# A change to a kernel

A Trainium2 kernel in Tile. Each change is traced through the code before it is run; then its result is given, and at the end why.

## The inputs

From the reference program:

~~~python
D_MODEL = 1024
BATCH = 1
SEQ = 512
DEPTH = 2
N_MIXERS = 2
NORM_EPS = 1e-6
D_RNN = 128 * round(4 * D_MODEL / (3 * 128))
LRU_BLOCKS = 16
LRU_BLOCK = D_RNN // LRU_BLOCKS
LRU_C = 8.0
CONV_WIDTH = 4
FOX_HEADS = 16
FOX_HEAD_DIM = D_MODEL // FOX_HEADS
QUERY_BLOCK = 128
PEER_HEADS = 8
PEER_KEYS = 128
PEER_EXPERTS = PEER_KEYS * PEER_KEYS
PEER_TOPK = 16
PEER_QDIM = 256
PEER_HALF = PEER_QDIM // 2
TOKEN_CHUNK = 128
kernel_name = 'hybrid_rglru_fox_peer_adaln'
~~~

The reference program's inputs, by name, type and shape:

~~~text
x: float32 [1, 512, 1024]
c: float32 [1, 1024]
l0_mix_norm_g: float32 [1024]
l0_mix_mod_w: float32 [1024, 3072]
l0_mix_mod_b: float32 [3072]
l0_lru_in_w: float32 [1024, 2816]
l0_lru_conv_w: float32 [4, 1408]
l0_lru_conv_b: float32 [1408]
l0_lru_ra_w: float32 [16, 88, 88]
l0_lru_ra_b: float32 [1408]
l0_lru_ri_w: float32 [16, 88, 88]
l0_lru_ri_b: float32 [1408]
l0_lru_lambda: float32 [1408]
l0_lru_out_w: float32 [1408, 1024]
l0_ffn_norm_g: float32 [1024]
l0_ffn_mod_w: float32 [1024, 3072]
l0_ffn_mod_b: float32 [3072]
l0_peer_q_w: float32 [1024, 2048]
l0_peer_subkey1: float32 [8, 128, 128]
l0_peer_subkey2: float32 [8, 128, 128]
l0_peer_u: float32 [16384, 1024]
l0_peer_v: float32 [16384, 1024]
l1_mix_norm_g: float32 [1024]
l1_mix_mod_w: float32 [1024, 3072]
l1_mix_mod_b: float32 [3072]
l1_fox_in_w: float32 [1024, 4112]
l1_fox_f_b: float32 [16]
l1_fox_q_norm_g: float32 [64]
l1_fox_k_norm_g: float32 [64]
l1_fox_out_w: float32 [1024, 1024]
l1_ffn_norm_g: float32 [1024]
l1_ffn_mod_w: float32 [1024, 3072]
l1_ffn_mod_b: float32 [3072]
l1_peer_q_w: float32 [1024, 2048]
l1_peer_subkey1: float32 [8, 128, 128]
l1_peer_subkey2: float32 [8, 128, 128]
l1_peer_u: float32 [16384, 1024]
l1_peer_v: float32 [16384, 1024]
~~~

## The kernel

This version passes the check below. Parts that the changes do not touch are left out, as marked.

~~~python
import itertools
import concourse.bass as bass
import concourse.tile as tile
from concourse import mybir
F32 = mybir.dt.float32
F32R = mybir.dt.float32r
BF = mybir.dt.bfloat16
F16 = mybir.dt.float16
I32 = mybir.dt.int32
U32 = mybir.dt.uint32
AF = mybir.ActivationFunctionType
OP = mybir.AluOpType
AX = mybir.AxisListType
PSUM = bass.MemoryType.PSUM
S = 512
D = 1024
TC = S // 128
KD = D // 128
DR = 1408
NR = DR // 128
EPS = 1e-6
FH = 16
FE = 64
NU = 2
LATE = 2
PH = 8
PK = 128
TOPK = 16
ROWN = [TOPK // (i + 1) for i in range(TOPK)]
ROWO = [sum(ROWN[:i]) for i in range(TOPK)]
NCAND = sum(ROWN)
NEG = -3.0e38
NFIRST = 68
XT = 32
EARLY = (4, 0, 0, 2, 0, 2, 2, 2)
NEARLY = sum(EARLY)
PUMP = (4.15, 1.35)
QROWS = 6
LAG = 2
AHEAD = 6
RX = 20
RS = 1.6
GP = ((54.4 + 1.3 * RX) * RS + 119.7 + 1.35 * (XT - RX)) / (NFIRST - 13)
GSCALE = 32768.0
M1 = 6
RING = 8
# ... lines 47 to 56 stand in the diff
def pool(tc, **kw):
    return tc.tile_pool(reuse_waits="tile", **kw)
def padded(pool, n, shape, dtype, **kw):
    size = 1
    for x in shape[1:]:
        size *= x
    t = pool.tile([shape[0], n + size], dtype, **kw)[:, n:]
    return t if len(shape) == 2 else t.rearrange("p (a b c) -> p a b c", b=shape[2], c=shape[3])
def bcast_rows(ap, n, length):
    return bass.AP(tensor=ap.tensor, offset=ap.offset, ap=[[0, n], [1, length]])
def setup(tc, ctx, g, x, c, out):
    nc = tc.nc
    g.tc, g.nc = tc, nc
    g.const = ctx.enter_context(pool(tc, name="const", bufs=1))
    g.hp = ctx.enter_context(pool(tc, name="hp", bufs=1))
    g.wraw = ctx.enter_context(pool(tc, name="wraw", bufs=2))
    g.wsp = ctx.enter_context(pool(tc, name="wsp", bufs=4))
    g.rows = ctx.enter_context(pool(tc, name="rows", bufs=1))
    g.small = ctx.enter_context(pool(tc, name="small", bufs=2))
    g.work = ctx.enter_context(pool(tc, name="work", bufs=2))
    g.dram = ctx.enter_context(pool(tc, name="dram", bufs=1, space=bass.MemoryType.DRAM))
    g.sc = g.const.tile([128, D], F32, name="sc")
    nc.sync.dma_start(g.sc, bcast_rows(c, 128, D))
    nc.scalar.activation(g.sc, g.sc, AF.Silu)
    xs = [g.dram.tile([S, D], F32, name=f"xs{i}") for i in range(3)]
    g.outs = [x[0], *xs, out[0]]
    g.xdram = x[0]
    ji = offsets(g, g.work)
    g.ident = g.const.tile([128, 128], F32, name="ident")
    nc.vector.tensor_scalar(g.ident, ji, 0.0, None, op0=OP.is_equal)
    g.identr = g.const.tile([128, 128], F32R, name="identr")
    nc.vector.tensor_copy(g.identr, g.ident)
    g.mhalf = g.const.tile([128, 1], F32, name="mhalf")
    nc.vector.memset(g.mhalf, -0.5)
    g.spare = g.const.tile([128, 48], F32, name="spare")
    g.order = range(TC)
    g.nw = None
def offsets(g, pool):
    ji = pool.tile([128, 128], I32, name="ji", tag="ji", bufs=1)
    g.nc.gpsimd.iota(ji, pattern=[[1, 128]], base=0, channel_multiplier=-1)
    return ji
def load_x(g, queue):
    for _ in x_loads(g, queue):
        pass
    g.nguard = pool(g.tc, name="nw", bufs=TC, side="right")
    g.nw = g.nguard.__enter__()
    g.rown = {}
def x_loads(g, queue):
    g.xguard = pool(g.tc, name="xp", bufs=1, side="right")
    xp = g.xguard.__enter__()
    g.X = []
    g.xnext = g.outs.pop(0)
    for t in range(TC):
        xt = xp.tile([128, D], F32, name=f"x{t}")
        queue.dma_start(xt, g.xdram[t * 128:(t + 1) * 128, :])
        g.X.append(xt)
        yield
def store_x(g, t, half=None):
    ds = slice(0, D) if half is None else slice(half * 512, half * 512 + 512)
    g.tc.keep_in_program_order(g.nc.scalar.dma_start(g.xnext[t * 128:(t + 1) * 128, ds], g.X[t][:, ds]))
def drop_x(g):
    if g.nw:
        g.nguard.__exit__(None, None, None)
        g.nw = None
    g.xguard.__exit__(None, None, None)
    g.xdram = g.xnext
class Stream:
    def __init__(self, g, items, ahead=3):
        self.g, self.ahead = g, ahead
        self.blocks = [(i, b) for i in items for b in range(i[2])]
        self.raw, self.parts = None, []
        self.n = self.loads = 0
        self.third = None
        self.on_pool = False
        self.next = None
        self.spare = None
        self.hold = None
        self.pin = lambda x: x
        self.folded = None
    def fetch(self):
        (src, shape, n), b = next(x for x in self.blocks[len(self.parts):] if x[1] == 0)
        self.loads += 1
        raw, bufs = self.g.wraw, 2
        if self.third and self.loads % 3 == 0:
            raw, bufs = self.third[self.loads // 3 % len(self.third)], 1
        self.next = raw.tile([128, n, *shape], F32, name="wraw", tag="wraw", bufs=bufs)
        self.g.nc.sync.dma_start(self.next, src)
    def fill(self, last):
        g, nc = self.g, self.g.nc
        last = min(last, len(self.blocks) - 1)
        while len(self.parts) <= last:
            (src, shape, n), b = self.blocks[len(self.parts)]
            if b == 0:
                if self.next is None:
                    self.fetch()
                self.raw, self.next = self.next, None
            raw = self.raw[:, b]
            sp = self.spare or g.wsp
            hi = sp.tile([128, *shape], F32R, name="whi", tag="whi")
            if src is self.folded:
                self.pin(nc.scalar.activation(hi, raw, AF.Copy))
                c = slice(32, 32 + FH)
                self.pin(nc.vector.tensor_sub(hi[:, :, c], raw[:, :, c], hi[:, :, :FH]))
                self.parts.append((hi,))
                continue
            lo = sp.tile([128, *shape], F32R, name="wlo", tag="wlo")
            self.pin(nc.scalar.activation(hi, raw, AF.Copy))
            if self.hold is None:
                self.pin((nc.gpsimd if self.on_pool else nc.vector).tensor_sub(lo, raw, hi))
            else:
                self.hold.append((lo, raw, hi))
            self.parts.append((hi, lo))
# ... lines 169 to 177 left out
def mod_gen(g, pool, mwT, sub, rows, bufs=2, pin=True, queue=None, ring=None, unit=1.2):
# ... lines 179 to 186 left out
    for k, r in enumerate(rows):
# ... lines 188 to 192 left out
        if KD <= r < 2 * KD:
            nc.vector.tensor_scalar(dot, dot, sub.b[:, r:r + 1], 1.0, op0=OP.add, op1=OP.add)
# ... lines 195 to 197 left out
        if k + bufs < len(rows):
            got.append(load(rows[k + bufs]))
        yield unit
def mod_pool(g, pool, mwT, sub, rows, bufs):
    nc = g.nc
    V, A, P = nc.vector, nc.scalar, nc.gpsimd
    pin = g.tc.keep_in_program_order
    if any(KD <= r < 2 * KD for r in rows):
        bg = pool.tile([128, KD], F32, name="mbg", tag="mbg", bufs=1)
        V.scalar_tensor_tensor(bg, sub.b[:, KD:2 * KD], 1.0, sub.g, op0=OP.add, op1=OP.mult)
    def summed(r, wf):
        dot = pool.tile([128, 1], F32, name="qdot", tag="qdot", bufs=4)
        pin(A.activation(wf, wf, AF.Copy, accum_out=dot))
# ... lines 211 to 221 left out
    for k, r in enumerate(rows):
        wf = got.pop(0)
        pin(P.tensor_tensor(wf, wf, g.sc, op=OP.mult))
        late.append((r, wf))
        if len(late) > LAG:
            summed(*late.pop(0))
        if k + bufs - LAG < len(rows):
            got.append(load(rows[k + bufs - LAG]))
# ... lines 230 to 237 left out
    line = g.dram.tile([KD, 128], F32, name="line", tag="line", bufs=2)
    ps = psum.tile([128, S], F32, name="pacc", tag="acc")
# ... lines 240 to 244 left out
def natural(g, psum, h, tokens, out, half, tag="tp", bufs=1):
    ps = psum.tile([128, 4, 128], F32, name="nat", tag=tag, bufs=bufs)
    for k in range(4):
        for i, part in enumerate(h):
# ... lines 249 to 251 left out
def split(g, hi, lo, raw, eng=None):
    g.nc.scalar.activation(hi, raw, AF.Copy)
    (eng or g.nc.vector).tensor_sub(lo, raw, hi)
def norm_first(g, mwT, sub):
    tc, nc = g.tc, g.nc
    V, A, T = nc.vector, nc.scalar, nc.tensor
# ... lines 258 to 262 left out
    with pool(tc, name="mw0", bufs=10) as mw, pool(tc, name="nw", bufs=2) as nw, \
# ... lines 264 to 287 left out
        V.scalar_tensor_tensor(bg, sub.b[:, KD:2 * KD], 1.0, sub.g, op0=OP.add, op1=OP.mult)
# ... lines 289 to 308 left out
        for t in g.order:
# ... lines 310 to 312 left out
            if t < 2:
                columns.append(dot((0, KD + 1)[t]))
        columns.pop(0)()
        w, ps, hold = [], [], []
        def high(b):
            g.stream.spare, g.stream.hold, g.stream.pin = nw if b < 2 else None, hold, pin
            w.append(g.stream.take(0))
            g.stream.spare, g.stream.hold, g.stream.pin = None, None, lambda x: x
        def products(s):
            for b in range(min(s + 1, m)):
                if s == b:
                    ps.append(g.lps.tile([128, S], F32, name="pacc", tag="acc"))
# ... lines 325 to 333 left out
        for k in range(KD):
# ... lines 335 to 339 left out
            if k + 1 < KD:
                if k:
                    columns.append(dot(KD + k + 1))
                columns.append(dot(k + 1))
# ... lines 344 to 355 left out
def normed_rows(g, nw, t, bufs=3):
    nc = g.nc
    V, A = nc.vector, nc.scalar
    X = g.X[t]
    xn = nw.tile([128, D], F32, name="xn", tag="xn", bufs=bufs)
    ss = nw.tile([128, 2], F32, name="ss", tag="ss")
    half = [slice(i * D // 2, (i + 1) * D // 2) for i in range(2)]
    for i in range(2):
        A.activation(xn[:, half[i]], X[:, half[i]], AF.Square, scale=D ** -0.5, accum_out=ss[:, i:i + 1])
    ms = nw.tile([128, 1], F32, name="ms", tag="ms")
    V.tensor_scalar(ms, ss[:, 0:1], ss[:, 1:2], EPS, op0=OP.add, op1=OP.add)
# ... lines 367 to 371 left out
def squares(g, t, i):
    if t not in g.rown:
        g.rown[t] = [g.nw.tile([128, n], F32, name=name, tag=name)
                     for n, name in ((D, "xn"), (2, "ss"), (1, "ms"), (1, "rs"))]
    xn, ss = g.rown[t][:2]
    half = slice(i * D // 2, (i + 1) * D // 2)
    g.tc.keep_in_program_order(g.nc.scalar.activation(xn[:, half], g.X[t][:, half], AF.Square, scale=D ** -0.5,
                                                      accum_out=ss[:, i:i + 1]))
def root(g, t):
    _, ss, ms, rs = g.rown[t]
    pin = g.tc.keep_in_program_order
    pin(g.nc.vector.tensor_scalar(ms, ss[:, 0:1], ss[:, 1:2], EPS, op0=OP.add, op1=OP.add))
# ... lines 384 to 389 left out
def norm(g, cols, ffn):
    tc, nc = g.tc, g.nc
    V, A, T = nc.vector, nc.scalar, nc.tensor
# ... lines 393 to 395 left out
    with pool(tc, name="hw", bufs=2) as nw, pool(tc, name="nps1", bufs=1, space=PSUM) as psum:
# ... lines 397 to 412 left out
        with pool(tc, name="nps0", bufs=1, space=PSUM) as psum0:
# ... lines 414 to 420 left out
            for i in range(int(ffn), 2):
                squares(g, last, i)
            root(g, last)
# ... lines 424 to 443 left out
def proj_early(g, psum, h, m, n=S, between=None):
# ... lines 445 to 447 left out
    ps = [psum.tile([128, S], F32, name="pacc", tag="acc")[:, :n] for _ in range(m)]
# ... lines 449 to 457 left out
def proj_t(g, psum, h, n=S, bank=None, pin=lambda x: x):
    nc = g.nc
    whi, wlo = g.stream.take()
    hhi, hlo = h
    ps = (psum.tile([128, S], F32, name="pacc", tag="acc") if bank is None else bank)[:, :n]
# ... lines 463 to 475 left out
def out_plan(src, nk):
    plan = []
    for half in range(2):
        k = 0
        while k < nk:
            n = 2 if k + 4 <= nk else 1
            m = min(2, nk - k)
            plan.append((src[half][:, k:k + n * m, :], (m, 512), n))
            k += n * m
    return plan
def out_proj(g, psum, y, nk, grow, bg, third):
    T = g.nc.tensor
    yhi, ylo = y
    load_x(g, g.nc.gpsimd)
    for half in range(2):
# ... lines 491 to 493 left out
        held = 2 + half
# ... lines 495 to 509 left out
        for t in range(TC):
# ... lines 511 to 515 left out
            if not half:
                squares(g, t, 0)
                bg.pump(1.2)
            elif t < TC - 1:
                if t:
                    scaled(g, t - 1)
                squares(g, t, 1)
                root(g, t)
# ... lines 524 to 531 left out
    def tile(self, *a, **k):
        self.n += 1
        return self.pools[(self.n - 1) % len(self.pools)].tile(*a, **k)
# ... lines 535 to 559 left out
def lru(g, h, head, conv, bias, lam, during, grow_fn, after):
    tc, nc = g.tc, g.nc
    V, A = nc.vector, nc.scalar
    with pool(tc, name="lruy", bufs=1) as ly:
# ... lines 564 to 566 left out
        with pool(tc, name="lru", bufs=1) as lp, pool(tc, name="lruw", bufs=2) as lw:
# ... lines 568 to 581 left out
            V.tensor_scalar(den, th, 3.0, None, op0=OP.add)
            V.reciprocal(den, den)
            V.tensor_scalar(u, th, -1.0, 1.0, op0=OP.mult, op1=OP.add)
# ... lines 585 to 594 left out
            with pool(tc, name="lps2", bufs=2, space=PSUM) as psum2:
# ... lines 596 to 599 left out
                def gates(chunks):
                    sg, T, m = {}, {}, {}
                    for o in chunks:
                        gh, gl = g.stream.take()
                        ins = [i for i in (o - 1, o, o + 1) if 0 <= i < NR]
                        for w in range(2):
# ... lines 606 to 611 left out
                            sg[o, w] = lw.tile([128, S], F32, name=f"sg{w}", tag=f"sg{w}")
                            A.activation(sg[o, w], ps, AF.Tanh, scale=0.5, bias=gb[:, w, o:o + 1])
                    for o in chunks:
                        r = sg[o, 0]
# ... lines 616 to 618 left out
                    for o in chunks:
                        m[o] = lw.tile([128, S], F32, name="m", tag="m")
                        tc.keep_in_program_order(A.activation(m[o], T[o], AF.Sqrt, scale=0.25))
                    for o in chunks:
                        a, i_ = sg[o, 0], sg[o, 1]
                        V.scalar_tensor_tensor(m[o], a, 1.0, m[o], op0=OP.add, op1=OP.mult)
                        V.scalar_tensor_tensor(i_, i_, 1.0, xc[o], op0=OP.add, op1=OP.mult)
                        V.tensor_mul(m[o], m[o], i_)
                        hs = T[o]
                        V.tensor_tensor_scan(hs, a, m[o], 0.0, op0=OP.mult, op1=OP.add)
                        V.tensor_mul(hs, hs, ge[o])
                        split(g, yhi[:, o, :], ylo[:, o, :], hs)
                for j in range(NR):
# ... lines 632 to 637 left out
                    for k in (2, 1, 0):
                        V.scalar_tensor_tensor(xc[j], xp[:, k:k + S], cv[:, j, k:k + 1], xc[j],
                                               op0=OP.mult, op1=OP.add)
                    xh[j] = lw.tile([128, S], F32R, name="xh", tag="xh", bufs=4)
                    xl[j] = lw.tile([128, S], F32R, name="xl", tag="xl", bufs=4)
                    split(g, xh[j], xl[j], xc[j])
# ... lines 644 to 657 left out
def finish_mixer(g, y, nk, grow, after):
    with pool(g.tc, name="ysp", bufs=1) as yp, pool(g.tc, name="mw", bufs=2) as mw, \
# ... lines 660 to 663 left out
        for k in range(nk):
            split(g, yhi[:, k, :], ylo[:, k, :], y[:, k, :])
        out_proj(g, psum, (yhi, ylo), nk, grow, Background(*after(mw)), mw)
def atanh2(g, out, u, u2):
    V = g.nc.vector
    V.tensor_mul(u2, u, u)
    n = 8
    V.tensor_scalar(out, u2, 2.0 / (2 * n + 1), 2.0 / (2 * n - 1), op0=OP.mult, op1=OP.add)
    for k in range(n - 2, -1, -1):
        V.tensor_mul(out, out, u2)
        V.tensor_scalar(out, out, 2.0 / (2 * k + 1), None, op0=OP.add)
# ... lines 675 to 687 left out
def peer_plan(q_w, sk, uT, v):
# ... lines 689 to 696 left out
    for k in range(-AHEAD // 2, PK // 2):
        if k >= 0:
            plan.append(down[k])
        if k + AHEAD // 2 < PK // 2 and not stored(k + AHEAD // 2):
            plan.append(up[k + AHEAD // 2])
    return plan
def peer(g, norm_fn, u, v, grow_fn, query_rows, nq, last_rows, nd, cost):
    tc, nc = g.tc, g.nc
    V, A, T = nc.vector, nc.scalar, nc.tensor
# ... lines 706 to 711 left out
    with pool(tc, name="pk", bufs=1) as pk:
# ... lines 713 to 724 left out
        def first_up(psum, c, ps=None):
            ps = proj_t(g, psum, h, NX) if ps is None else ps
            at = pa.tile([128, NX], F32, name="at", tag="at", bufs=4)
# ... lines 728 to 731 left out
        for i, c in enumerate(ups_after(0)):
            if i == 2:
                done.append(proj_t(g, None, h, NX, bank))
# ... lines 735 to 762 left out
        def search(hd):
# ... lines 764 to 767 left out
            for i in range(8):
                n = ROWN[i]
                V.tensor_tensor(cand[:, :, ROWO[i]:ROWO[i] + n], v2[:, :, 0:n],
                                v1[:, :, i:i + 1].to_broadcast([128, TC, n]), op=OP.add)
            V.tensor_tensor(cand[:, :, ROWO[8]:NCAND], v1[:, :, 8:16],
                            v2[:, :, 0:1].to_broadcast([128, TC, 8]), op=OP.add)
            for t in range(TC):
                top16(top[:, t, hd, :], pos[:, t, hd, :], cand[:, t, :], NCAND)
        def queries(pw, psum, banks):
# ... lines 777 to 780 left out
            def scores(hd, w, qh, ql, skh, skl):
# ... lines 782 to 787 left out
                turned.append((hd, w, sc))
# ... lines 789 to 800 left out
            for hd in range(PH):
                for w in range(2):
# ... lines 803 to 812 left out
                    todo.append([hd, w, qh, ql])
# ... lines 814 to 833 left out
        def fold(x, n, last):
            while n > 2:
                V.tensor_tensor(x[:, 0:n // 2, :], x[:, 0:n:2, :], x[:, 1:n:2, :], op=OP.add)
                n //= 2
            a, b = (x[:, i, :].rearrange("p (h k) -> p h k", h=PH) for i in range(2))
            V.tensor_tensor(last, a, b, op=OP.add)
        def route_half(t, q):
            if q == 0:
# ... lines 842 to 848 left out
                for w, src in enumerate((d1, idxs[1][:, t])):
# ... lines 850 to 852 left out
                    env["tab"].append(x)
# ... lines 854 to 880 left out
        def weights():
# ... lines 882 to 885 left out
            V.tensor_reduce(gs, ex, axis=AX.X, op=OP.add)
            V.reciprocal(gs, gs)
        def route(t):
# ... lines 889 to 895 left out
            e.append(gt.rearrange("p a b -> p (a b)"))
            if t >= nd - 1:
                ei = (pk if t >= nd else rt).tile([128, 128], I32, name="ei", tag="ei" if t >= nd else "back")
                V.scalar_tensor_tensor(ei, e[0], float(PK), e[1], op0=OP.mult, op1=OP.add)
                e.append(ei)
            yield RS * 1.1
        def looked_up(t, pu, pw, psum):
# ... lines 903 to 912 left out
            def fetch(j):
# ... lines 914 to 926 left out
                rows.append(r)
# ... lines 928 to 958 left out
            V.reciprocal(inv[own], most[own])
# ... lines 960 to 981 left out
        def dense_gates(t, pu, pw, psum, todo):
# ... lines 983 to 989 left out
            for i, s in enumerate((e1, e2, gt)):
# ... lines 991 to 1021 left out
            for b in range(8):
# ... lines 1023 to 1039 left out
                todo.append((t * 8 + b, p2, pg))
            if t == nd - 1:
                products(*todo.pop())
        def gathered(t, out):
# ... lines 1044 to 1047 left out
                rows = env["gat"].tile([128, D], F32, name="rows", tag="gat")
# ... lines 1049 to 1058 left out
            for j in range(128):
# ... lines 1060 to 1062 left out
                if j + RING < 128:
                    ahead.append(fetch(u, j + RING))
# ... lines 1065 to 1067 left out
            for j in range(128):
# ... lines 1069 to 1074 left out
                else:
                    i = V.scalar_tensor_tensor(acc, r, w, acc, op0=OP.mult, op1=OP.add)
                tc.keep_in_program_order(i)
                yield 1.2
            out.append(acc)
# ... lines 1080 to 1092 left out
        for t in range(nd, TC):
            rest.append([])
            late.append(gathered(t, rest[-1]))
# ... lines 1096 to 1119 left out
        with pool(tc, name="vw", bufs=2) as vw, pool(tc, name="vps", bufs=2, space=PSUM) as psum:
# ... lines 1121 to 1197 left out
            for t in range(TC - 1, -1, -1):
# ... lines 1199 to 1204 left out
                for d in range(2):
# ... lines 1206 to 1209 left out
                    add = add_gated(g, t, ds, acc[t][d] if t < nd else rest[t - nd][0][:, ds], env["grow"])
                    if t:
                        add()
                        if g.outs:
                            squares(g, t, d)
                    else:
                        late.append(add)
                for d, add in enumerate(late):
                    add()
# ... lines 1219 to 1223 left out
                elif t:
                    if t < TC - 1:
                        scaled(g, t + 1)
                    root(g, t)
# ... lines 1228 to 1230 left out
def log_sigmoid(g, lp, z, n):
    V, A = g.nc.vector, g.nc.scalar
    a, b, c, d = (lp.tile([n, S], F32, name=f"ls{i}", tag=f"ls{i}") for i in range(4))
    A.activation(a, z, AF.Abs)
    A.activation(a, a, AF.Tanh, scale=0.5)
    V.tensor_scalar(b, a, 3.0, None, op0=OP.add)
    V.reciprocal(b, b)
    V.tensor_scalar(a, a, -1.0, 1.0, op0=OP.mult, op1=OP.add)
    V.tensor_mul(a, a, b)
    atanh2(g, c, a, b)
    V.tensor_scalar(d, z, 0.0, None, op0=OP.min)
# ... lines 1242 to 1249 left out
def fox(g, norm_fn, fb, qg, kg, during, grow_fn, after):
    tc, nc = g.tc, g.nc
    V, A, T = nc.vector, nc.scalar, nc.tensor
    cx = g.dram.tile([FH, 2, 4, S], F32R, name="cx")
    with pool(tc, name="foxy", bufs=1) as fy:
# ... lines 1255 to 1258 left out
        with pool(tc, name="fox", bufs=1) as fp:
# ... lines 1260 to 1262 left out
            def values(half, own, psum, ws, between=None):
                acc = {t: psum.tile([128, 512], F32, name="vacc", tag="vacc", bufs=2) for t in own}
                for i in range(KD // 2):
                    if len(ws) == i:
                        ws.append(g.stream.take(0))
# ... lines 1268 to 1280 left out
            for _ in steps:
                pass
            qgc = fp.tile([128, 1], F32, name="qgc")
            nc.sync.dma_start(qgc, qg)
            kgc = fp.tile([128, 1], F32, name="kgc")
            nc.sync.dma_start(kgc, kg)
            V.tensor_scalar(qgc, qgc, FE ** -0.5, None, op0=OP.mult)
            fbc = fp.tile([FH, 1], F32, name="fbc")
            nc.sync.dma_start(fbc, fb)
            sel = fp.tile([128, 128 + NU * 4 - 2], F32, name="sel")
            V.memset(sel, 0.0)
            for hd in range(2):
                r = NU * 4 - 2 + hd
                V.memset(sel[hd * 64:hd * 64 + 64, r:r + 1], 1.0)
            def chosen(i, u):
                r = NU * 4 - 2 - u * 4 - i * 2
                return sel[:, r:r + 128]
            selT = fp.tile([128, 2, NU, 128], F32R, name="selT")
            mask = fp.tile([128, 128], F32, name="mask")
            V.tensor_scalar(mask, offsets(g, g.work), 0.5, -1.0e30, op0=OP.is_gt, op1=OP.mult)
            with pool(tc, name="foxf", bufs=1) as ff, \
                    pool(tc, name="fps0", bufs=1, space=PSUM) as psum:
                values(0, order[2:], psum, ws)
                ps = psum.tile([128, S], F32, name="pacc", tag="acc")
                wf, = g.stream.take()
                for k in range(KD):
                    for x in h:
                        T.matmul(ps, wf[:, k, :], x[:, k, :], start=(k == 0 and x is hhi), stop=(k == KD - 1 and x is hlo))
                z = ff.tile([FH, S], F32, name="z")
                A.activation(z, ps[32:32 + FH], AF.Copy)
                V.scalar_tensor_tensor(z, ps[:FH], fbc, z, op0=OP.add, op1=OP.add)
                lf = log_sigmoid(g, ff, z, FH)
                one = ff.tile([FH, S], F32, name="one")
                V.tensor_tensor(one, z, z, op=OP.is_equal)
                cum = ff.tile([FH, S], F32, name="cum")
                V.tensor_tensor_scan(cum, one, lf, 0.0, op0=OP.mult, op1=OP.add)
                oner = ff.tile([FH, S], F32R, name="oner")
                V.tensor_copy(oner, one)
                ch = ff.tile([FH, S], F32R, name="ch")
                cl = ff.tile([FH, S], F32R, name="cl")
                split(g, ch, cl, cum)
                nch = ff.tile([FH, S], F32R, name="nch")
                ncl = ff.tile([FH, S], F32R, name="ncl")
                V.tensor_scalar(nch, ch, -1.0, None, op0=OP.mult)
                V.tensor_scalar(ncl, cl, -1.0, None, op0=OP.mult)
                for side, rows in enumerate(((oner, oner, ch, cl), (nch, ncl, oner, oner))):
                    for i, r in enumerate(rows):
                        tc.keep_in_program_order(nc.gpsimd.dma_start(cx[:, side, i, :], r))
                for i in range(2):
                    for u in range(NU):
                        ps = psum.tile([128, 128], F32, name="selps", tag="selps", bufs=2)
                        T.transpose(ps, chosen(i, u), g.ident)
                        A.activation(selT[:, i, u, :], ps, AF.Copy)
                ws = []
                values(1, order[:2], eps, ws)
                values(1, order[2:], psum, ws)
            eguard.__exit__(None, None, None)
            with pool(tc, name="foxw", bufs=2) as fw, \
                    pool(tc, name="fps", bufs=2, space=PSUM) as psum:
                pin = tc.keep_in_program_order
                n = S // NU
                stacks, pending = {}, []
                count = {"chunk": 0, "slot": 0}
                def product(*a, **k):
                    pin(T.matmul(*a, **k))
                def soon(chunks, act, slot=0):
                    pending.append((count["chunk"] + chunks, slot, act))
                def proj(done):
                    whi, wlo = g.stream.take()
                    ps = psum.tile([128, S], F32, name="pacc", tag="acc")
                    for k in range(KD):
                        product(ps, whi[:, k, :], hhi[:, k, :], start=(k == 0), stop=False)
                        product(ps, whi[:, k, :], hlo[:, k, :], start=False, stop=False)
                        product(ps, wlo[:, k, :], hhi[:, k, :], start=False, stop=(k == KD - 1))
                        if k == KD - 1:
                            done(ps)
                        yield
                def early_gate(j):
                    def done(ps):
                        A.activation(y[:, j, :], ps, AF.Tanh, scale=0.5)
                    return proj(done)
                def late_gate(j):
                    def done(ps):
                        sg = fw.tile([128, S], F32, name="sg", tag="sq", bufs=1)
                        A.activation(sg, ps, AF.Tanh, scale=0.5)
                        soon(0, lambda: V.scalar_tensor_tensor(y[:, j, :], sg, 1.0, y[:, j, :], op0=OP.add, op1=OP.mult),
                             (j + 1) * 8 + LAGP + LAGS)
                    return proj(done)
                def pair(j, lag):
                    ss = psum.tile([128, n], F32, name="ssq", tag="n", bufs=1)
                    raw, root = [], []
                    def evicted(i, gc):
                        def done(ps):
                            sq = fw.tile([128, S], F32, name="sq", tag="sq", bufs=1)
                            A.activation(sq, ps, AF.Square)
                            raw.append(fw.tile([128, S], F32, name="raw", tag=f"raw{i}"))
                            A.activation(raw[i], ps, AF.Copy, scale=gc)
                            soon(SQL, lambda: squares(i, sq))
                        return done
                    def squares(i, sq):
                        for u in range(NU):
                            product(ss, chosen(i, u), sq[:, u * n:(u + 1) * n], start=(i == 0 and u == 0),
                                    stop=(i == 1 and u == NU - 1))
                        if i == 1:
                            V.tensor_scalar(ss, ss, 1.0 / FE, EPS, op0=OP.mult, op1=OP.add)
                            V.reciprocal(ss, ss)
                            A.activation(ss, ss, AF.Sqrt)
                            root.extend(fw.tile([128, n], F32R, name=x, tag=x, bufs=1) for x in ("rh", "rl"))
                            split(g, *root, ss)
                            soon(lag, lambda: scaled_by(0))
                            soon(lag + 2, lambda: scaled_by(1))
                            soon(lag + 2, lambda: stacked(j, raw), (j - 1) * 8)
                    def scaled_by(i):
                        b = psum.tile([128, S], F32, name="rsb", tag="n", bufs=1)
                        for u in range(NU):
                            us = slice(u * n, (u + 1) * n)
                            product(b[:, us], selT[:, i, u, :], root[0], start=True, stop=False)
                            product(b[:, us], selT[:, i, u, :], root[1], start=False, stop=True)
                        V.tensor_mul(raw[i], raw[i], b)
                    for i, gc in enumerate((qgc, kgc)):
                        yield from proj(evicted(i, gc))
                def stacked(j, raw):
                    qn, kn = raw
                    stacks[j] = []
                    for par in range(2):
                        own = slice(par * 64, par * 64 + 64)
                        oth = slice(64 - par * 64, 128 - par * 64)
                        hd = j * 2 + par
                        qs = fw.tile([128, S], F32R, name="qs", tag="qs", bufs=4)
                        qx = fw.tile([68, S], F32R, name="qx", tag="qx", bufs=4)
                        A.activation(qs[own], qn[own], AF.Copy)
                        V.tensor_sub(qs[oth], qn[own], qs[own])
                        A.activation(qx[0:64], qn[own], AF.Copy)
                        nc.gpsimd.dma_start(qx[64:68], cx[hd, 0])
                        stacks[j].append([qs, qx])
                    for par in range(2):
                        own = slice(par * 64, par * 64 + 64)
                        oth = slice(64 - par * 64, 128 - par * 64)
                        hd = j * 2 + par
                        ks = fw.tile([128, S], F32R, name="ks", tag="ks", bufs=4)
                        kx = fw.tile([68, S], F32R, name="kx", tag="kx", bufs=4)
                        A.activation(ks[own], kn[own], AF.Copy)
                        A.activation(ks[oth], kn[own], AF.Copy)
                        V.tensor_sub(kx[0:64], kn[own], ks[own])
                        nc.gpsimd.dma_start(kx[64:68], cx[hd, 1])
                        stacks[j][par] += [ks, kx]
                def fillers():
                    yield from pair(0, 12)
                    for j in range(LATE):
                        yield from early_gate(j)
                    yield from pair(1, LAGR)
                    for j in range(2, KD):
                        yield from pair(j, LAGR)
                    for j in range(LATE, KD):
                        yield from late_gate(j)
                bg = Background(*during(fw))
                fill = fillers()
                live = [True]
                def due(every=False):
                    k = 0
                    while k < len(pending):
                        c, slot, act = pending[k]
                        if count["slot"] >= slot and (every or count["chunk"] >= c):
                            pending.pop(k)
                            act()
                        else:
                            k += 1
                def step(m=1):
                    for _ in range(m):
                        if live[0]:
                            live[0] = next(fill, 0) is None
                        count["chunk"] += 1
                        due()
                class Head:
                    pass
                def scores(x, qb):
                    if qb == 0:
                        if x.par == 0:
                            x.vs = fw.tile([128, TC, 4, 64], F32R, name="vs", tag="vs")
                            x.vj = vt[:, :, x.j * 128:(x.j + 1) * 128]
                            split(g, x.vs[:, :, 0:4:3, :], x.vs[:, :, 1:3, :], x.vj.rearrange("p t (a b) -> p t a b", b=64))
                        x.pt = []
                    m = (qb + 1) * 128
                    qsl = slice(qb * 128, m)
                    qs, qx, ks, kx = stacks[x.j][x.par]
                    sc = psum.tile([128, S], F32, name="s", tag="s")
                    product(sc[:, :m], qs[:, qsl], ks[:, :m], start=True, stop=False)
                    product(sc[:, :m], qx[:, qsl], kx[:, :m], start=False, stop=True)
                    V.tensor_add(sc[:, qsl], sc[:, qsl], mask)
                    nm = fw.tile([128, 1], F32, name="nm", tag="nm", bufs=4)
                    V.tensor_reduce(nm, sc[:, :m], axis=AX.X, op=OP.max, negate=True)
                    p = fw.tile([128, S], F32, name="p", tag="p", bufs=LAGP + 2)
                    l = fw.tile([128, 1], F32, name="l", tag="l", bufs=4)
                    A.activation(p[:, :m], sc[:, :m], AF.Exp, bias=nm, accum_out=l)
                    V.reciprocal(l, l)
                    V.tensor_scalar(p[:, :m], p[:, :m], l, None, op0=OP.mult)
                    return p
                def turned(x, qb, p):
                    tp = psum.tile([128, TC, 128], F32, name="tp", tag="tp")
                    for kb in range(qb + 1):
                        pin(T.transpose(tp[:, kb, :], p[:, kb * 128:kb * 128 + 128], g.ident))
                    half = qb // 2
                    if qb == 2 * half:
                        x.pt.append([fw.tile([128, qb + 2, 256], F32R, name=f"{t}{half}", tag=f"{t}{half}", bufs=1)
                                     for t in ("pth", "ptl")])
                    pth, ptl = x.pt[half]
                    hsl = slice(qb % 2 * 128, qb % 2 * 128 + 128)
                    split(g, pth[:, :qb + 1, hsl], ptl[:, :qb + 1, hsl], tp[:, :qb + 1, :])
                def summed(x, half):
                    if half == 0:
                        x.o = psum.tile([128, S], F32, name="o", tag="o", bufs=1)
                    nk = 2 * half + 2
                    for kb in range(nk):
                        first = max(0, kb - 2 * half) * 128
                        v = x.vs[:, kb, 2 * x.par:2 * x.par + 2, :].rearrange("p a b -> p (a b)")
                        for w in x.pt[half]:
                            product(x.o[:, half * 256 + first:half * 256 + 256], v, w[:, kb, first:],
                                    start=(kb == 0 and w is x.pt[half][0]), stop=(kb == nk - 1 and w is x.pt[half][1]))
                    if half == 0:
                        return
                    own = slice(x.par * 64, x.par * 64 + 64)
                    oth = slice(64 - x.par * 64, 128 - x.par * 64)
                    yj = y[own, x.j, :].rearrange("p (a b) -> p a b", b=128)
                    to = x.vj[own] if x.j < LATE else yj
                    parts = [x.o[w].rearrange("p (a b) -> p a b", b=128) for w in (own, oth)]
                    A.activation(to, parts[1], AF.Copy)
                    V.tensor_tensor(to, parts[0], to, op=OP.add)
                    if x.j < LATE:
                        V.scalar_tensor_tensor(yj, yj, 1.0, to, op0=OP.add, op1=OP.mult)
                step(4 * KD + LATE * KD)
                heads, before = [], []
                pace = 0.0
                slots = 8 * KD
                while True:
                    i = count["slot"]
                    hd, qb = divmod(i, TC)
                    now = None
                    if i < slots:
                        x = Head()
                        x.j, x.par = divmod(hd, 2)
                        if qb == 0:
                            if x.par:
                                x.vs, x.vj = heads[-1].vs, heads[-1].vj
                            heads.append(x)
                        x = heads[-1]
                        now = (x, qb, scores(x, qb))
                    elif not pending and not live[0]:
                        break
                    pace += PACE
                    m = int(pace)
                    pace -= m
                    step(m - m // 2)
                    before.append(now)
                    was = before.pop(0) if len(before) > LAGP else None
                    if was:
                        turned(*was)
                    step(m // 2)
                    at = (i - LAGP - LAGS) % TC, (i - LAGP - LAGS) // TC
                    if at[0] in (1, 3) and 0 <= at[1] < 2 * KD:
                        summed(heads[at[1]], at[0] // 2)
                    count["slot"] += 1
                    due()
                    if i % 6 == 2:
                        bg.pump(1.2)
                    if i == slots - 8:
                        grow = grow_fn(psum)
                bg.finish()
        finish_mixer(g, y, KD, grow, after)
def model(tc, *aps):
    from contextlib import ExitStack
    a = dict(zip(NAMES, aps))
    g = Ctx()
    subs = ("l0_mix", "l0_ffn", "l1_mix", "l1_ffn")
    with ExitStack() as ctx:
        setup(tc, ctx, g, a["x"], a["c"], a["out"])
# ... lines 1556 to 1599 left out
def layouts(inp):
# ... lines 1601 to 1624 left out
    for w, name in enumerate(("l0_lru_ra_w", "l0_lru_ri_w")):
# ... lines 1626 to 1665 left out
def kernel(**inputs):
# ... lines 1667 to 1671 left out
    aps = [nc.dram_tensor(k, v.shape, mybir.dt.from_np(v.dtype), kind="ExternalInput").ap() for k, v in arrays.items()]
    aps.append(nc.dram_tensor("out_0_dram", (1, S, D), F32, kind="ExternalOutput").ap())
# ... lines 1674 to 1677 left out
~~~

## The check

Each version is built for the chip and then run in the instruction-level simulator with its race detector on. The run must end, and the outputs must be finite and agree with the reference within bounds. A version can fail by a data race, a semaphore race, a deadlock, NaN or inf, wrong values, a read of memory that it has not written, or a refusal by the build. The simulator fills memory that was never written with NaN and refuses most reads of bytes that still belong to an earlier tile. Tile gives a tile its slot at its first write; tiles of one tag take their slots in the order in which the code first writes them, while other ready work may be reordered; a deadlock over slots is found when the kernel is built.

## Change 1, to the kernel above

~~~diff
--- before.py
+++ after.py
@@ -47,10 +47,10 @@
 MB = 2
 LP = 1.55
 AT = 4
-LAGR = 5
+LAGR = 8
 LAGP = 2
 LAGS = 1
-SQL = 4
+SQL = 6
 PACE = 2.15
 class Ctx:
     pass
~~~

### Trace

1. Hunk 1, first line: `LAGR` goes from 5 to 8. It is the `lag` of `pair(j, LAGR)` for j = 1 to 7, and sets when `scaled_by(0)`, `scaled_by(1)` and `stacked` run. It touches the PSUM tag "n" (bufs=1), the tags "rh"/"rl" (bufs=1) and "raw0"/"raw1". Second line: `SQL` goes from 4 to 6. It is the delay from an eviction to `squares(i, sq)`, and touches tag "sq" (bufs=1) and `ss` of tag "n".

2. Clock. `step` does `next(fill, 0)`, then `count["chunk"] += 1`, then `due()`. An act registered by `soon(n, ...)` at chunk value c runs in the `due()` that sees c + n. `due()` runs after every chunk, so the delays are exact. These acts, except `stacked`, use slot 0, so `count["slot"] >= slot` never holds them back. `proj` calls `done(ps)` on its eighth trip, before the increment.

3. First trips. `step(4 * KD + LATE * KD)` is 48 chunks: pair(0, 12) takes chunks 0 to 15, two early gates 16 to 31, pair(1) 32 to 47. Pair 0 evicts q at count 7, so `squares(0)` runs at 13. It evicts k at 15, so `squares(1)` runs at 21. `scaled_by` runs at 21 + 12 = 33 and at 35.

4. Is "sq" with one buffer still free in time? Pair 1 evicts q at 39, and `squares(0, sq)` reads that tile at 45. The next `sq` is written at 47. After k at 47 the read is at 53 and pair 2's q eviction at 55. The first late gate's `sg` shares the tag and is written 8 chunks after the last k eviction, while that read comes at 6. The reads are still issued two chunks ahead of each reuse, so this closes.

5. "rh"/"rl": pair 1 writes `root` at 53, and `scaled_by(1)` reads it at 53 + 8 + 2 = 63. Pair 2 writes its own at its `squares(1)`, count 63 + 6 = 69. The order 63 before 69 holds.

6. Tag "n", pairs 0 and 1. Both `ss = psum.tile([128, n], F32, name="ssq", tag="n", bufs=1)` and `b = psum.tile([128, S], F32, name="rsb", tag="n", bufs=1)` share one slot. Pair 0 writes `ss` at 13 and 21 and is finished with it there; its `b` tiles come at 33 and 35. Pair 1 opens its `ss` at 45, so there is no overlap.

7. Tag "n", pairs 1 and 2. Pair 1's `squares(1)` at 53 registers `scaled_by(0)` for 61 and `scaled_by(1)` for 63. Pair 2 takes chunks 48 to 63 and evicts q at 55, so its `squares(0)` is due at 61. At 61 `pending` holds pair 1's acts first: `scaled_by(0)` runs, `scaled_by(1)` stays, then pair 2's `squares(0)` runs and makes the first write of pair 2's `ss`. That tile takes the one slot after the first `b` is read by `V.tensor_mul(raw[i], raw[i], b)`.

8. At 63 pair 1's `scaled_by(1)` writes its second `b`, which needs the same slot. Can pair 2's `ss` have been released? Its remaining uses are the i == 1 matmuls into `ss`, the `V.tensor_scalar`, the reciprocal, the Sqrt and the `split`, all issued at 69. The release therefore depends on instructions at 69.

9. Can the scheduler move the 69 matmuls in front of the 63 ones? `product` is `pin(T.matmul(*a, **k))`, with `pin = tc.keep_in_program_order`, so the TensorE matmuls keep code order. The `b` matmul at 63 waits for release of `ss`, and that release needs the `ss` matmuls at 69, which stand behind the `b` matmul. That is a cycle.

10. Does the old spacing fit the same model? With 4 and 5, pair 1's `squares(1)` is at 51, its `scaled_by` calls at 56 and 58, and pair 2's `squares(0)` at 59. The second `b` is used up one chunk before the next `ss` opens, so the model agrees with the passing version.

11. Middle and last trips: consecutive pairs from 1 to 7 are 16 chunks apart, so the same collision would recur up to pair 7. `stacked` has its own slot gate and is not reached before the cycle.

12. Weighing: "sq" and "rh"/"rl" survive. The single "n" slot is asked for by the second `b` of pair 1 while pair 2's half-accumulated `ss` owns it, in a fixed PE order. This does not depend on timing, so the forecast is a deadlock over slots, found when the kernel is built.

Verdict before the run: it deadlocks (chance of passing: 3 in 100).

### Result

The version deadlocked.

~~~text
DeadlockException: Deadlock detected!
Tile vs_16152 (needed by I-16153, InstActivation from kernel.py::253) is waiting for a slot of tag 'vs' (without tag= or offset=, a tile's tag is its name) of pool 'foxw' (bufs=2); all of that tag's slots are held by vs_15571, vs_15847.
Tile wraw_16267 (needed by I-16268, InstDMACopy from kernel.py::143) is waiting for a slot of tag 'wraw' (without tag= or offset=, a tile's tag is its name) of pool 'wraw' (bufs=2); all of that tag's slots are held by wraw_15690, wraw_15976.
Tile mw_15884 (needed by I-15885, InstDMACopy from kernel.py::183) is waiting for a slot of tag 'gat' of pool 'foxw' (bufs=1); all of that tag's slots are held by mw_15651.
Tile whi_15839 (needed by I-15841, InstActivation from kernel.py::163) is waiting for a slot of tag 'whi' (without tag= or offset=, a tile's tag is its name) of pool 'wsp' (bufs=4); all of that tag's slots are held by whi_15465, whi_15536, whi_15586, whi_15692.
Tile rsb_15774 (needed by I-15775, InstMatmult from kernel.py::1345) is waiting for a slot of tag 'n' of pool 'fps' (bufs=1); all of that tag's slots are held by ssq_15585.
If the tiles on a line above must be live at the same time, raise bufs= for their tag or give some of them another tag.
  line 1674, in kernel: with tile.TileContext(nc) as tc:
~~~

## Trying a fix

Steps 7 to 9 found it: `rsb_15774` is pair 1's second `b`, `ssq_15585` is pair 2's open `ss`, the slot is tag 'n' of `fps`. `LAGR = 8` set it off. This repair opens `ss` after that `b`; delaying only `squares(0)` keeps both new lags.

~~~diff
--- before.py
+++ after.py
@@ -1376,5 +1376,5 @@
                             raw.append(fw.tile([128, S], F32, name="raw", tag=f"raw{i}"))
                             A.activation(raw[i], ps, AF.Copy, scale=gc)
-                            soon(SQL, lambda: squares(i, sq))
+                            soon(SQL + 2 - 2 * i, lambda: squares(i, sq))
                         return done
                     def squares(i, sq):
~~~

Pair 2's `squares(0)` moves from 61 to 63. Pair 1's `scaled_by(1)`, also due at 63, was registered first and runs first; the 16-chunk period repeats this. The new risk is the single "sq": the q tile is now read in the `due()` at 63, just before the trip that evicts k at 63. That order holds. `squares(1)`, "rh"/"rl" and PSUM space stay unchanged, so a pass is likely. Chance of passing: 90 in 100.

The patched version passed the check.

The run confirms that moving `squares(0)` two chunks later cures the deadlock and brings out no second fault in the check; the patched version was not run on a chip. `LAGR` 8 and the k side's `SQL` 6 stay, but the q side waits 8. Both margins around `squares(0)` are now zero: at 63 the second `b` precedes `squares(0)` by registration only, and on the q side "sq" loses step 4's two spare chunks; the k side keeps its two.

## Why change 1 failed

The deciding rule is about the order in which the code opens tiles of a single-buffered tag. From pair 1 on, a pair's last `b` comes SQL + `lag` + 2 chunks after its k eviction; the next pair's `ss` opened 8 + SQL chunks after it. SQL cancels, so `lag` + 2 must be no more than 8. The old `LAGR` of 5 gave 7, one chunk to spare; 8 gives 10.

On a chip. The build stops while the instructions are being ordered, so no program exists and nothing reaches a chip.

The trace in hindsight. The forecast was right, and steps 7 to 9 decided it. Their counts and the old ones in step 10 (51, 56, 58, 59) recompute correctly.

Step 11 is false where it says that `stacked` "is not reached before the cycle": pair 0's runs at 35, its gate being (0 - 1) * 8 = -8, and pair 1's gate is 0, so it is issued at 63 right after the second `b`. Step 2 is too broad if its exception of `stacked` alone is read to cover all acts: `late_gate` also registers one with a slot of its own, `(j + 1) * 8 + LAGP + LAGS`. The verdict depends on neither.

That `keep_in_program_order` fixes the order of the matmuls was read from its name; the deadlock agrees. The patched version leaves those pins alone and passes once the second `b` is asked for before `ss` opens.

To carry over. When a delay in a software pipeline is lengthened, recount first and last use of every single-buffered tag across neighbouring iterations: here, with the matmuls kept in code order, a half-accumulated `ss` must not open before the previous pair's last `b`, which with equal delays on both sides needs `lag` + 2 to be no more than the 8 chunks to the next q eviction.
